# A change to a kernel

A Trainium2 kernel in raw Bass. Each change is traced through the code before it is run; then its result is given, and at the end why.

## The inputs

From the reference program:

~~~python
D_MODEL = 1024
BATCH = 1
SEQ = 128
DEPTH = 2
DEC_BATCH = 1
DEC_SEQ = 1024
PAST_LEN = 128
GRID_W = 64
HEAD_DIM = 64
H_ATTN = 6
KV_ATTN = 2
H_MLSTM = 4
H_NBHD = 6
D_FF = 4 * D_MODEL
Q_BLOCK = 128
MLSTM_CHUNK = 64
NA_ROWS = 8
NA_COLS = 16
ROPE_THETA = 10000.0
EPS = 1e-6
N_MOD = 6
W_ATTN = H_ATTN * HEAD_DIM
W_KV = KV_ATTN * HEAD_DIM
W_MLSTM = H_MLSTM * HEAD_DIM
W_NBHD = H_NBHD * HEAD_DIM
MIX_WIDTH = W_ATTN + W_MLSTM + W_NBHD
N_GATES = 4 * H_MLSTM
IN_SPLITS = (W_ATTN, W_KV, W_KV, W_MLSTM, W_MLSTM, W_MLSTM, W_MLSTM, N_GATES, W_NBHD, W_NBHD, W_NBHD)
IN_WIDTH = sum(IN_SPLITS)
kernel_name = "hybrid_diffusion_gqa_mlstm_natten_step"
~~~

The reference program's inputs, by name, type and shape:

~~~text
x_prompt: float32 [1, 128, 1024]
x_sample: float32 [1, 1024, 1024]
c: float32 [1, 1024]
cache_k_attn: float32 [1, 2, 128, 2, 64]
cache_v_attn: float32 [1, 2, 128, 2, 64]
cache_k_nbhd: float32 [1, 2, 128, 6, 64]
cache_v_nbhd: float32 [1, 2, 128, 6, 64]
state_mlstm_C: float32 [1, 2, 2, 4, 64, 64]
state_mlstm_n: float32 [1, 2, 2, 4, 64]
state_mlstm_m: float32 [1, 2, 2, 4]
c_ctx: float32 [1024]
w_ada: float32 [2, 1024, 6144]
b_ada: float32 [2, 6144]
g_pre_mix: float32 [2, 1024]
g_post_mix: float32 [2, 1024]
g_pre_ffn: float32 [2, 1024]
g_post_ffn: float32 [2, 1024]
w_in: float32 [2, 1024, 2832]
q_norm_attn: float32 [2, 64]
k_norm_attn: float32 [2, 64]
mlstm_gate_bias: float32 [2, 16]
mlstm_out_norm: float32 [2, 4, 64]
nbhd_rel_bias: float32 [2, 6, 15, 31]
w_out: float32 [2, 1024, 1024]
w_ffn_up: float32 [2, 1024, 4096]
w_ffn_down: float32 [2, 4096, 1024]
~~~

## The kernel

This version passes the check below. Parts that the changes do not touch are left out, as marked.

~~~python
from contextlib import ExitStack
import concourse.bass as bass
import concourse.mybir as mybir
import numpy as np
ALU = mybir.AluOpType
ACT = mybir.ActivationFunctionType
AX = mybir.AxisListType
F32 = mybir.dt.float32
F32R = mybir.dt.float32r
P = 128
D = 1024
KD = D // P
DEPTH = 2
LAT = 8
NT = LAT + 1
PROMPT = LAT
TOK = NT * P
PROMPT_SLOT = 8
CTX_SLOT = 9
NSLOT = 10
HD = 64
GRID_W = 64
ROWS = 16
NA_ROWS = 8
NA_COLS = 16
# ... lines 26 to 35 left out
N_CTX = P
TABLE_AT = (0, N_CTX + 3 * P, 2 * N_CTX + 5 * P)
TABLE = 3 * N_CTX + 7 * P
CW = 3 * P
# ... lines 40 to 47 left out
    index = np.full((P, TABLE), (2 * NA_ROWS - 1) * (2 * NA_COLS - 1), np.int64)
# ... lines 49 to 64 left out
    ident = np.eye(P, dtype=f)
# ... lines 66 to 70 left out
    for half, x in enumerate((pos // GRID_W, pos % GRID_W)):
# ... lines 72 to 88 left out
    spread = np.zeros((P, P), f)
# ... lines 90 to 108 left out
        self.eng, self.sem, self.n = eng, sem, 0
# ... lines 110 to 113 left out
def build(nc, I, O):
    sems = {}
    with ExitStack() as ctx:
        sem_stack = ExitStack()
        dve_step = act_step = pool_step = None
        def sem(name):
            if name not in sems:
                sems[name] = sem_stack.enter_context(nc.semaphore(name))
            return sems[name]
        def open_section():
            nonlocal dve_step, act_step, pool_step
            dve_step = Steps(nc.vector, sem("dve_steps"))
            act_step = Steps(nc.scalar, sem("act_steps"))
            pool_step = Steps(nc.gpsimd, sem("pool_steps"))
        def close_section():
            numbers = sorted(s.num for s in sems.values())
            first = 0
            for i, n in enumerate(numbers):
                if i + 1 == len(numbers) or numbers[i + 1] != n + 1:
                    nc.all_engine_barrier(sems_to_clear=range(numbers[first], n + 1))
                    first = i + 1
            sem_stack.close()
            sems.clear()
        names = {}
        def sb(name, shape, stack=ctx, dtype=F32):
            names[name] = names.get(name, 0) + 1
            return stack.enter_context(nc.sbuf_tensor(f"{name}_{names[name]}", shape, dtype))
# ... lines 141 to 144 left out
        ps = ctx.enter_context(nc.psum_tensor("ps", [P, 8, 512], F32))
        psf = ps[:, :, :].rearrange("p b n -> p (b n)")
# ... lines 147 to 160 left out
        og_dram = dram("b_output_gate", (P, NT * 256))
        ident = sb("ident_sb", [P, P])
# ... lines 163 to 179 left out
        mix = sb("mix", [P, NT, D])
        mix_flat = mix[:, :, :].rearrange("p t n -> p (t n)")
        mix_turned = mix_flat[:, 0:6 * TOK].rearrange("p (k n) -> p k n", n=TOK)
# ... lines 183 to 186 left out
        ring_at = nc.sbuf_base
# ... lines 188 to 193 left out
        outside = rows_at_lo2[:, 0:TABLE]
# ... lines 195 to 204 left out
        a_V = gate_flat[:, 2304:3584].rearrange("p (t n) -> p t n", n=P)
        a_ctx_k = gate_flat[:, 3584:3712]
        late_stores = ctx.enter_context(nc.semaphore("late_stores"))
        mix_r = nc.alloc_sbuf_tensor_at("mix_rounded", [P, NT, D], F32R, offset=mix_at)
        stack_at = aligned(nc.sbuf_base)
        def rounded_at(name, shape, offset):
            return nc.alloc_sbuf_tensor_at(name, shape, F32R, offset=offset)
        def plain_at(name, n, offset):
            return nc.alloc_sbuf_tensor_at(name, [P, n], F32, offset=offset)
        a_KH = rounded_at("a_kT_high", [P, 2, NSLOT * P], stack_at)
        a_KL = rounded_at("a_kT_low", [P, 2, NSLOT * P], stack_at + 4 * 2560)
        A_KEEPS = 2 * 2560
        C_SET = 2 * TOK + 3 * 2560 + NSLOT * P
        second = plain_at("c_second_set", C_SET, stack_at)
        c_sets = [
            (rounded_at("c_q0", [P, 2, TOK], hT_at + 4 * 6 * TOK), rounded_at("c_k_high0", [P, 2, NSLOT * P], w_raw_at),
             rounded_at("c_k_low0", [P, 2, NSLOT * P], ring_at + 4 * 3584), gate_flat[:, 0:1280], ring_flat[:, 0:2560]),
            (rounded_at("c_q1", [P, 2, TOK], stack_at), rounded_at("c_k_high1", [P, 2, NSLOT * P], stack_at + 4 * 2304),
             rounded_at("c_k_low1", [P, 2, NSLOT * P], stack_at + 4 * 4864), second[:, 7424:8704], second[:, 8704:11264]),
        ]
        c_sets.append(c_sets[0][:4] + (gate_flat[:, 1280:3840],))
        c_sets = [(q, kh, kl, v.rearrange("p (t n) -> p t n", n=P), t.rearrange("p (j n) -> p j n", j=2)) for q, kh, kl, v, t in c_sets]
# ... lines 227 to 257 left out
            def _(sp):
                for k, t in (("ident", ident[:, :]), ("causal", causal_given), ("row_select", select_given),
                             ("chunk_tables", chunk_tables[:, :]),
                             ("bias_select", bias_select[:, :, :])):
                    sp.dma_start(t, I[k]).then_inc(sem("constants_loaded"), 16)
                sp.wait_ge(sem("constants_loaded"), 5 * 16)
            @block.gpsimd
            def _(pool):
                pool.memset(ones[:, :], 1.0)
                pool.memset(small[:, :], 0.0)
                pool.memset(minus_half[:, :], -0.5)
            @block.scalar
            def _(act):
                act.dma_start(condT[:, :, :], I["condT"]).then_inc(sem("cond_loaded"), 16)
                act.wait_ge(sem("cond_loaded"), 16)
                act.activation(cond_e[:, :, :], condT[:, :, 0:2], ACT.Exp, scale=-1.0).then_inc(sem("cond_exp"), 1)
            @block.vector
            def _(dve):
                step = Steps(dve, sem("silu_steps"))
                dve.wait_ge(sem("cond_exp"), 1)
                step(dve.tensor_scalar(cond_e[:, :, :], cond_e[:, :, :], 1.0, None, ALU.add))
                step(dve.reciprocal(cond_e[:, :, :], cond_e[:, :, :]))
                step(dve.tensor_tensor(condT[:, :, 0:2], condT[:, :, 0:2], cond_e[:, :, :], ALU.mult))
                dve.wait_ge(sem("constants_loaded"), 5 * 16)
                step(dve.tensor_copy(ident_r[:, :], ident[:, :]))
                step(dve.tensor_copy(causal[:, :, :], causal_given))
                step(dve.tensor_copy(row_select[:, :, :, :], select_given))
        close_section()
        for l in range(DEPTH):
            w_in = I["w_in"][l].rearrange("(k p) n -> p k n", p=P)
            def load_output_weights(sp, k, loaded):
                w_out, slot = I["w_out"][l], w_raw[:, k % 3, :]
                if k % KD < 3:
                    sp.dma_start(slot[half(0)], w_out[k % KD * HD:(k % KD + 1) * HD, :]).then_inc(loaded, 16)
                    sp.dma_start(slot[half(1)], w_out[(3 + k % KD) * HD:(4 + k % KD) * HD, :]).then_inc(loaded, 16)
# ... lines 293 to 302 stand in the diff
                    sp.dma_start(kl[half(j), j].bitcast(F32), c_kl_dram[pair, j]).then_inc(loaded, 16)
                sp.dma_start(v[:, 0:NT, :], c_v_dram[pair]).then_inc(loaded, 16)
                sp.dma_start(v[:, CTX_SLOT, :], I["cache_v_nbhd"][l, :, pair * P:(pair + 1) * P]).then_inc(loaded, 16)
            C_LOADS, C_TABLE_LOADS = 6 * 16, 2 * 16
# ... lines 307 to 317 left out
            def mask_tables(pool, pair, done):
                for j in range(2):
                    a = pool.tensor_tensor(c_sets[pair][4][:, j, :], c_sets[pair][4][:, j, :], outside, ALU.add)
                a.then_inc(done, 1)
# ... lines 322 to 336 left out
                def sem(self, name):
                    return sem(f"{self.tag}_{name}")
# ... lines 339 to 435 left out
                        def _(sp):
                            for c in range(mods.ring):
                                mods.load(sp, c)
                            mods.load_rows(sp)
                            for t in range(NT):
                                if t == AHEAD:
                                    for c in range(mods.ring, mods.n * KD):
                                        mods.load(sp, c)
                                sp.dma_start(x[:, t, :], x_tile(t, x_given)).then_inc(sem(f"in_x_loaded{t}"), 16)
                            for p in range(3):
                                load_projection(sp, l, p, sem("next_w_loaded"))
                            sp.wait_ge(sem("next_w_loaded"), 16 * 4)
                        @block.tensor
                        def _(pe):
                            for v in range(2):
                                for k in range(KD):
                                    mods.multiply_piece(pe, v * KD + k)
                                mods.add_bias(pe, v)
                            for v in range(2):
                                mods.turn_row(pe, v)
                            for t in range(NT):
                                pe.wait_ge(sem("in_normed"), t + 1)
                                if t >= 2:
                                    pe.wait_ge(sem("in_modulated_dve"), t - 1)
                                    pe.wait_ge(sem("in_modulated_act"), t - 1)
                                for k in range(KD):
                                    mm = pe.transpose(turned_to(t, k), x[:, t, k * P:(k + 1) * P], ident[:, :])
                                mm.then_inc(sem("in_turned"), 1)
# ... lines 464 to 491 left out
                        def _(pool):
                            mods.clear_rows(pool)
                            for t in range(NT):
                                pool.wait_ge(sem("in_squared"), t + 1)
                                pool_step(pool.tensor_scalar(rstd[:, t:t + 1], ssq[:, t:t + 1], 1.0 / D, EPS, ALU.mult, ALU.add))
                                pool.tensor_tensor(rstd[:, t:t + 1], rstd[:, t:t + 1], minus_half[:, 0:1], ALU.pow).then_inc(sem("in_rstd"), 1)
# ... lines 498 to 516 left out
            def half(j):
                return slice(j * HD, (j + 1) * HD)
            def high_parts(act, src, q=None, k=None, scale=1.0):
                for j in range(2):
                    if q is not None:
                        a = act.mul(q[half(j), j], src[half(j)], scale)
                    else:
                        act.copy(k[half(j), j], src[half(j)])
                        a = act.copy(k[half(1 - j), j], src[half(j)])
                return a
            def low_parts(dve, src, q=None, k=None, k_low=None, scale=1.0):
                for j in range(2):
                    if q is not None:
                        a = dve.scalar_tensor_tensor(q[half(1 - j), j], src[half(j)], scale, q[half(j), j].bitcast(F32), ALU.mult, ALU.subtract)
                    else:
                        a = dve.tensor_tensor(k_low[half(j), j], src[half(j)], k[half(j), j].bitcast(F32), ALU.subtract)
                return a
            def unit_operands(q, k, k_low, j, segments):
                return (q[:, j], [(k[:, j, a:z], k_low[:, j, a:z], c) for a, z, c in segments])
# ... lines 536 to 550 stand in the diff
# ... lines 551 to 558 left out
# ... lines 559 to 577 stand in the diff
# ... lines 578 to 586 left out
                    def apply(p):
                        pair = (2 * p, 2 * p + 1)
                        nk = units[2 * p]["n"] // P
# ... lines 590 to 594 left out
                        for k in range(nk):
                            for j, i in enumerate(pair):
                                pe.matmul(out_p(p)[half(j), :], units[i]["v"][k], PT[:, i % 4, k * P:(k + 1) * P],
                                          start=(k == 0), stop=(k == nk - 1))
                        pe.wait_ge(rden_spread, p + 1)
# ... lines 600 to 611 stand in the diff
# ... lines 612 to 617 left out
                def scalar(act):
# ... lines 619 to 634 left out
                    for p in range(nu // 2):
# ... lines 636 to 639 left out
# ... lines 640 to 645 stand in the diff
                        u = units[i]
# ... lines 647 to 660 left out
                    for p in range(nu // 2):
# ... lines 662 to 664 left out
# ... lines 665 to 670 stand in the diff
                return tensor, scalar, vector
            def strip_attention(tag, units, own):
                nu = len(units)
                n_keys = 4 * P
                P_sb = sb(f"{tag}_probs", [P, 4, n_keys], own)
                PT = sb(f"{tag}_probsT", [P, 2, n_keys], own)
                spread, rden_T = c_spread, c_rden_T
# ... lines 678 to 767 left out
                def vector(dve):
# ... lines 769 to 797 left out
                    for p in range(nu // 2):
# ... lines 799 to 803 left out
                        if p >= 1:
# ... lines 805 to 816 stand in the diff
                C_FIRST = first_job[NA + NB]
                scaled = [NA + NB + c for c in range(9) if c % 3 == 2]
                split_jobs = [q for q, (kind, p, n) in enumerate(jobs) if kind == "piece" and p >= NA + NB and (p - NA - NB) % 3]
                turns, place_of = [], {}
# ... lines 821 to 832 left out
# ... lines 833 to 838 stand in the diff
                    cos = sb("cos_sb", [P, LAT, HD], own)
                    sin = sb("sin_sb", [P, LAT, HD], own)
# ... lines 841 to 844 left out
                    work = sb("p_work", [P, 2560 + 4 * CW + 3 * CW], own)
# ... lines 846 to 858 left out
                    OG = mix[:, :, 512:784]
# ... lines 860 to 893 left out
# ... lines 894 to 899 stand in the diff
                        return ps[:, 4 + i % 2, 0:CW]
                    def stage_of(q):
                        return stage[:, staged.index(q) % 4, :]
# ... lines 903 to 911 left out
                    with nc.Block() as block:
                        @block.sync
                        def _(sp):
# ... lines 915 to 918 left out
                                    sp.wait_ge(sem("p_evicted"), q + 1)
# ... lines 920 to 923 left out
                                    sp.wait_ge(sem("p_turned_copied"), i + 1)
                                    to = (b_k_dram if p < NA + 2 else b_v_dram)[:, 3 * n:3 * n + 3, (p - NA) % 2 * P:(p - NA) % 2 * P + P]
                                    sp.dma_start(to, stage_t[:, i % 3, :].rearrange("t (a c) -> t a c", a=3)).then_inc(sem(f"p_turned_stored{i % 3}"), 16)
                            def store_piece(p):
# ... lines 928 to 930 left out
                                elif p >= NA + NB:
                                    c = p - NA - NB
                                    pair, stored = c // 3, sem(f"p_strips_stored{c % 2}")
                                    if c % 3 == 0:
                                        sp.wait_ge(sem("p_turned_copied"), place_of["rows", (pair, 2)] + 1)
                                        v = strips[:, (c + 1) % 2, 1, :].rearrange("p (t n) -> p t n", n=P)
# ... lines 937 to 943 stand in the diff
                                        store_c_queries(sp, pair, high, low, last)
                                    else:
                                        store_c_keys(sp, pair, high, low, 0, TOK, last)
                                        sp.wait_ge(sem("p_turned_copied"), place_of["prompt", pair] + 1)
# ... lines 948 to 959 left out
                            for p in range(len(pieces)):
                                if p + 3 < len(pieces):
                                    sp.wait_ge(sem("piece_lo"), p + 1)
                                    load_projection(sp, l, p + 3, sem(f"p_loaded{p % 3}"))
                                if p == 4:
                                    sp.wait_ge(sem("b_gates_cleared"), 1)
                                    for d in range(2):
                                        sp.dma_start(m_in[32 * d:32 * d + 4, 0:1], I["state_m"][l, d]).then_inc(sem("b_m0_loaded"), 16)
                                    sp.wait_ge(sem("c_ctx_low"), 3)
                                    for pair in range(3):
# ... lines 970 to 975 stand in the diff
                                    sp.dma_start(O["new_v_attn"][l], a_V[:, PROMPT_SLOT, :]).then_inc(sem("p_rest_stored"), 16)
                                    sp.wait_ge(sem("b_stabiliser_done"), 1)
                                    for d in range(2):
# ... lines 979 to 986 stand in the diff
                            sp.wait_ge(sem("p_k_stored"), 3 * 16)
                            for s in range(4):
                                sp.wait_ge(sem(f"p_stage_stored{s}"), 16 * sum(1 for x, q in enumerate(staged) if x % 4 == s and keeps_columns(jobs[q][1])))
                            for s in range(3):
                                sp.wait_ge(sem(f"p_turned_stored{s}"), 16 * sum(1 for i in range(3 * NA, len(turned_jobs)) if i % 3 == s))
# ... lines 992 to 997 stand in the diff
                                if q >= 4:
                                    pe.wait_ge(sem("p_evicted"), q - 3)
                                if q - 4 in split_jobs:
                                    pe.wait_ge(sem("p_lowered"), split_jobs.index(q - 4) + 1)
                            def columns(q, p, n):
                                if n == 0:
                                    pe.wait_ge(sem("piece_lo"), p + 1)
# ... lines 1005 to 1011 left out
                                mm.then_inc(sem("p_projected"), 1)
# ... lines 1013 to 1021 left out
                                mm.then_inc(sem("p_projected"), 1)
                            def turn(i, what, x):
                                if i >= 2:
                                    pe.wait_ge(sem("p_turned_copied"), i - 1)
                                if what == "job":
                                    pe.wait_ge(sem("p_evicted"), x + 1)
                                    blocks = [stage_of(x)[:, m * P:(m + 1) * P] for m in range(3)]
# ... lines 1029 to 1035 stand in the diff
                                    blocks = [k_prompt]
                                for m, block_ in enumerate(blocks):
                                    mm = pe.transpose(turned_to(i)[:, m * P:(m + 1) * P], block_, ident[:, :])
# ... lines 1039 to 1047 left out
                                    pe.wait_ge(sem("a_keys_low"), e - 1)
                                elif e == 0:
                                    pe.wait_ge(sem("b_columns_copied"), 1)
                                    pe.wait_ge(sem("a_rotated"), NT)
# ... lines 1052 to 1067 left out
                            def turn_columns():
                                pe.wait_ge(sem("b_rows_ready"), 1)
                                for q in range(4):
                                    pe.transpose(ps[:, 6, q * P:(q + 1) * P], in_order[:, q, :], ident[:, :])
                                for d in range(2):
                                    r = slice(64 * d, 64 * d + 64)
# ... lines 1074 to 1079 stand in the diff
                                else:
# ... lines 1081 to 1092 left out
                                elif q == AT_LIMITS:
# ... lines 1094 to 1099 stand in the diff
                                if p >= 3:
                                    act.wait_ge(sem(f"p_loaded{p % 3}"), 16 * projection_loads(p))
# ... lines 1102 to 1108 stand in the diff
                                if kind == "gates":
                                    act.copy(OG[:, p, :], bank(q, 272)).then_inc(sem("p_evicted"), 1)
                                elif p < NA + NB:
                                    x = staged.index(q)
                                    if x >= 4 and staged[x - 4] in turned_jobs:
                                        act.wait_ge(sem("p_turned"), turned_jobs.index(staged[x - 4]) + 1)
                                    if stage_stores_before(x):
                                        act.wait_ge(sem(f"p_stage_stored{x % 4}"), 16 * stage_stores_before(x))
                                    act.mul(stage_of(q), bank(q, CW), SCALE if NA <= p < NA + 2 else 1.0).then_inc(sem("p_evicted"), 1)
# ... lines 1118 to 1121 left out
                                        act.wait_ge(sem("a_rotated"), NT)
# ... lines 1123 to 1132 left out
                                    a.then_inc(sem("p_evicted"), 1)
# ... lines 1134 to 1137 left out
                            def take_turned(i, what, x):
# ... lines 1139 to 1143 left out
                                    act.copy(k_natural, turned_to(i)[:, 0:P]).then_inc(sem("p_turned_copied"), 1)
# ... lines 1145 to 1148 left out
                                    act.copy(to, rows).then_inc(sem("p_turned_copied"), 1)
# ... lines 1150 to 1163 left out
                                act.copy(to, rows).then_inc(sem("p_turned_copied"), 1)
                            def keys_high(e):
                                act.wait_ge(sem("a_keys_turned"), e + 1)
# ... lines 1167 to 1172 stand in the diff
                            act.copy(og_hi[:, :, :], og_raw).then_inc(sem("og_hi"), 1)
                            for q, (kind, p, n) in enumerate(jobs):
# ... lines 1175 to 1180 left out
                                if q in AT_CTX:
                                    pair = AT_CTX.index(q)
                                    act.wait_ge(sem("c_ctx_turned"), pair + 1)
# ... lines 1184 to 1189 stand in the diff
                                    act.activation(e1, e1, ACT.Ln, bias=1.0).then_inc(sem("b_gate_ln"), 1)
                                elif q == AT_EXP:
# ... lines 1192 to 1195 left out
                                    act.activation(dec, dec, ACT.Exp).then_inc(sem("b_exponentials"), 1)
# ... lines 1197 to 1208 stand in the diff
                                slot = w_raw[:, p % 3, :]
                                pool_step(pool.tensor_scalar(slot, slot, SCALE, None, ALU.mult))
                                pool.sem_inc(sem("p_w_scaled"), 1)
# ... lines 1212 to 1223 left out
                            for t in range(NT + 2):
# ... lines 1225 to 1227 left out
                                        pool.wait_ge(sem("a_rotated"), u - 1)
# ... lines 1229 to 1232 left out
                                    pool.wait_ge(sem("p_turned_copied"), 3 * NA - 2 + t // 3)
# ... lines 1234 to 1241 left out
                                if t == NT - 2:
                                    piece_low(NA + 2)
                            for p in range(NA + 3, len(pieces)):
# ... lines 1245 to 1250 stand in the diff
                            dve.wait_ge(sem("a_rotary_loaded"), 32)
# ... lines 1252 to 1260 left out
                                    dve.sem_inc(sem("a_rotated"), 1)
# ... lines 1262 to 1270 left out
                                dve.sem_inc(sem("a_rotated"), 1)
# ... lines 1272 to 1282 left out
                            dve.wait_ge(sem("p_evicted"), GATES_DONE)
# ... lines 1284 to 1350 left out
                            dve.sem_inc(sem("b_columns_copied"), 1)
# ... lines 1352 to 1354 left out
                                dve.wait_ge(sem("p_evicted"), q + 1)
# ... lines 1356 to 1361 left out
                                a.then_inc(sem("p_lowered"), 1)
# ... lines 1363 to 1368 left out
                                dve.sem_inc(sem("b_output_gate"), 1)
                            for q in range(C_FIRST, len(jobs)):
# ... lines 1371 to 1374 left out
                                if q in AT_KEYS:
                                    e = AT_KEYS.index(q)
# ... lines 1377 to 1439 stand in the diff
                    units = []
                    for pair in range(3):
                        Q, KH, KL, V, tables = c_sets[pair]
                        for s in [PROMPT] + list(range(LAT)):
                            for j in range(2):
                                strip = slice(s * P, (s + 1) * P)
                                out = mix_turned[:, 3 + pair, :]
                                if s == PROMPT:
                                    segments, vs, nk, table, out = [(s * P, (s + 1) * P, 0)], [s], P, None, out[:, strip]
                                else:
                                    first, end = strip_window(s)
                                    nk = N_CTX + (end - first) * P
                                    segments = [(CTX_SLOT * P, (CTX_SLOT + 1) * P, 0), (first * P, end * P, N_CTX)]
                                    vs = [CTX_SLOT] + list(range(first, end))
# ... lines 1454 to 1456 left out
                                q, keys = unit_operands(Q[:, :, strip], KH, KL, j, segments)
# ... lines 1458 to 1816 left out
                                sp.wait_ge(sem("piece_lo"), i - 2)
# ... lines 1818 to 1842 left out
                                    sp.wait_ge(sem("piece_lo"), N_PIECES - 2 + p)
# ... lines 1844 to 1880 left out
                                pe.wait_ge(sem("piece_lo"), s + 1)
# ... lines 1882 to 1897 left out
                                pe.wait_ge(sem("piece_lo"), s + 1)
# ... lines 1899 to 1912 left out
                                pe.wait_ge(sem("piece_lo"), s + 1)
# ... lines 1914 to 2025 left out
                                pool.tensor_tensor(w_lo[:, i % 3, :], raw[:, i % 3, :], w_hi[:, i % 3, :].bitcast(F32), ALU.subtract).then_inc(sem("piece_lo"), 1)
# ... lines 2027 to 2103 left out
            open_section()
            if l == 0:
# ... lines 2106 to 2115 stand in the diff
            close_section()
            open_section()
# ... lines 2118 to 2138 left out
    index, _ = neighbourhood_tables()
# ... lines 2140 to 2171 left out
~~~

## The check

Each version is built for the chip and then run in the instruction-level simulator with its race detector on. The run must end, and the outputs must be finite and agree with the reference within bounds. A version can fail by a data race, a semaphore race, a deadlock, NaN or inf, wrong values, a read of memory that it has not written, or a refusal by the build. The simulator fills memory that was never written with NaN and refuses most reads of bytes that still belong to an earlier tile.

## Change 1, to the kernel above

~~~diff
--- before.py
+++ after.py
@@ -293,10 +293,15 @@
                 else:
                     r = 640 + (k % KD - 3) * P if k % KD < 6 else 384 + (k % KD - 6) * P
                     sp.dma_start(slot, w_out[r:r + P, :]).then_inc(loaded, 16)
-            def load_c(sp, pair, loaded, tables_loaded):
-                q, kh, kl, v, tables = c_sets[pair]
+            def load_c_tables(sp, pair, tables_loaded):
+                tables = c_sets[pair][4]
                 for j in range(2):
                     sp.dma_start(tables[:, j, :], I["bias_tables"][l, 2 * pair + j]).then_inc(tables_loaded, 16)
+            def load_c(sp, pair, loaded, tables_loaded):
+                load_c_tables(sp, pair, tables_loaded)
+                load_c_operands(sp, pair, loaded)
+            def load_c_operands(sp, pair, loaded):
+                q, kh, kl, v, _ = c_sets[pair]
                 sp.dma_start(q[:, :, :].bitcast(F32), c_q_dram[pair].rearrange("j p t -> p j t")).then_inc(loaded, 16)
                 sp.dma_start(kh[:, :, :].bitcast(F32), c_kh_dram[pair].rearrange("j p t -> p j t")).then_inc(loaded, 16)
                 for j in range(2):
@@ -536,15 +541,20 @@
             def clear_low(pool, k_low):
                 for j in range(2):
                     pool_step(pool.memset(k_low[half(1 - j), j].bitcast(F32), 0.0))
-            def attention(tag, units, own, n_keys):
+            def attention(tag, units, queries, n_turned, at, n_keys, counts):
                 nu = len(units)
                 P_sb = hflat[:, 0:2 * n_keys].rearrange("p (a n) -> p a n", a=2)
                 PT = hflat[:, 2 * n_keys:6 * n_keys].rearrange("p (a n) -> p a n", a=4)
-                spread = sb(f"{tag}_rden_spread", [P, 2, 2, HD], own)
-                rden_T = sb(f"{tag}_rdenT", [P, 2, P], own)
+                work = plain_at(f"{tag}_work_{l}", 4 * P, at)
+                spread = work[:, 0:2 * P].rearrange("p (a j d) -> p a j d", a=2, j=2)
+                rden_T = work[:, 2 * P:4 * P].rearrange("p (a n) -> p a n", a=2)
                 nmax = small[:, 64:68]
                 den = small[:, 68:72]
                 rden = small[:, 72:76]
+                def q_turned(i):
+                    return ps[:, (2, 4)[(i - n_turned) % 2], 0:3 * P].rearrange("p (m n) -> p m n", m=3)
+                def turned_in(p):
+                    return [i for i in (n_turned + 2 * p, n_turned + 2 * p + 1) if i < NT]
                 groups, count = [], [0, 0]
                 for i, u in enumerate(units):
                     g0 = []
@@ -559,19 +569,35 @@
                 turned, out_done = sem(f"{tag}_probs_turned"), sem(f"{tag}_out_done")
                 rden_spread, rden_turned, rden_copied = sem(f"{tag}_rden_spread"), sem(f"{tag}_rden_turned"), sem(f"{tag}_rden_copied")
                 def S(i, a, b):
-                    return psf[:, i % 2 * 1536 + a:i % 2 * 1536 + b]
+                    at = i % 2 * 1536
+                    if units[i]["n"] == P:
+                        at = (1, 5)[i % 2] * 512
+                    return psf[:, at + a:at + b]
                 def PTp(i, k, z):
                     at = (i % 2 * 3 + k // 3) * 512 + k % 3 * P
                     return psf[:, at:at + (z - k) * P]
                 def out_p(p):
-                    return ps[:, 6 + p % 2, 0:P]
+                    return ps[:, 6 + p % 2, p % 2 * 2 * P:p % 2 * 2 * P + P]
                 def rden_p(p):
-                    return ps[:, 6 + p % 2, P:2 * P]
+                    return ps[:, 6 + p % 2, p % 2 * 2 * P + P:p % 2 * 2 * P + 2 * P]
                 def tensor(pe):
+                    def turn_queries(i):
+                        if i >= n_turned + 2:
+                            pe.wait_ge(sem("a_q_low"), i - 1)
+                        for m in range(3):
+                            mm = pe.transpose(q_turned(i)[:, m, :], mix[:, i - 1, m * P:(m + 1) * P], ident[:, :])
+                        mm.then_inc(sem("a_q_turned"), 1)
                     def scores(i):
-                        if i >= 2:
+                        if i == 0:
+                            pe.wait_ge(sem("p_evicted"), counts["bank1"] + 1)
+                            pe.wait_ge(sem("p_lowered"), counts["bank1_split"])
+                        elif i == 1:
+                            pe.wait_ge(sem("p_turned_copied"), counts["turns"] - 1)
+                        else:
                             for gi, e, n, a, b in units[i - 2]["groups"]:
                                 pe.wait_ge(copied[e], n)
+                        if i % 6 == 0:
+                            pe.wait_ge(sem("a_q_low"), NT if i else 1)
                         stacked = units[i]["q"]
                         for k_hi, k_lo, c0 in units[i]["keys"]:
                             at = S(i, c0, c0 + k_hi.shape[1])
@@ -600,12 +626,19 @@
                         pe.transpose(rden_p(p), spread[:, p % 2, :, :].rearrange("p j d -> p (j d)"), ident[:, :]).then_inc(rden_turned, 1)
                     scores(0)
                     scores(1)
+                    pe.wait_ge(sem("p_evicted"), counts["jobs"])
+                    pe.wait_ge(sem("p_lowered"), counts["split"])
+                    pe.wait_ge(sem("p_turned_copied"), counts["turns"])
                     for p in range(nu // 2):
                         turn(2 * p)
                         turn(2 * p + 1)
                         for i in (2 * p + 2, 2 * p + 3):
                             if i < nu:
                                 scores(i)
+                        for i in turned_in(p):
+                            turn_queries(i)
+                        if p == 0:
+                            pe.wait_ge(sem("a_q_low"), n_turned)
                         apply(p)
                 def copy_groups(eng, e, i):
                     for gi, ge, n, a, b in units[i]["groups"]:
@@ -640,6 +673,9 @@
                         for i in (2 * p + 2, 2 * p + 3):
                             if i < nu:
                                 exp(i)
+                        for i in turned_in(p):
+                            act.wait_ge(sem("a_q_turned"), i + 1)
+                            high_parts(act, q_turned(i), q=queries(i)).then_inc(sem("a_q_high"), 1)
                     take_rden(nu // 2 - 1)
                 def vector(dve):
                     def maximum(i):
@@ -665,6 +701,11 @@
                         for i in (2 * p + 2, 2 * p + 3):
                             if i < nu:
                                 maximum(i)
+                        for i in turned_in(p):
+                            dve.wait_ge(sem("a_q_high"), i + 1)
+                            low_parts(dve, q_turned(i), q=queries(i)).then_inc(sem("a_q_low"), 1)
+                        if p == 1:
+                            dve.wait_ge(sem("p_og_stored"), 16)
                         if p >= 1:
                             output(p - 1)
                     output(nu // 2 - 1)
@@ -805,12 +846,17 @@
                             output(p - 1)
                     output(nu // 2 - 1)
                 return tensor, scalar, vector
-            def project():
+            def project_and_attend():
                 pieces = PIECES
                 NA, NB = len(A_PIECES), len(B_PIECES)
                 jobs = [("piece", p, n) for p in range(NA) for n in range(3)] + [("gates", t, 0) for t in range(NT)]
-                jobs += [("piece", p, n) for p in range(NA, len(pieces)) for n in range(3)]
+                jobs += [("piece", p, n) for p in range(NA, len(pieces) - 2) for n in range(3)]
+                KEY_PIECE, QUERY_PIECE = len(pieces) - 2, len(pieces) - 1
+                jobs += [("piece", p, n) for p, n in ((KEY_PIECE, 0), (KEY_PIECE, 1), (QUERY_PIECE, 0), (QUERY_PIECE, 1), (KEY_PIECE, 2), (QUERY_PIECE, 2))]
                 first_job = [jobs.index(("piece", p, 0)) for p in range(len(pieces))]
+                last_job = [jobs.index(("piece", p, 2)) for p in range(len(pieces))]
+                LO0_FREE = jobs.index(("piece", QUERY_PIECE, 0)) + 1
+                AT_QUERIES = (57, len(jobs) - 3, len(jobs) - 3, len(jobs) - 2, len(jobs) - 1)
                 GATES_DONE = 3 * NA + NT
                 staged = [q for q, (kind, p, n) in enumerate(jobs) if kind == "piece" and p < NA + NB]
                 turned_jobs = [q for q, (kind, p, n) in enumerate(jobs) if kind == "piece" and p < NA + 4]
@@ -833,6 +879,7 @@
                 AT_CTX = (3, 6, 9)
                 AT_KEYS = (46, 49, 52, 55)
                 KEY_TILES = ((0, 1, 2), (3, 4, 5), (6, 7, 8), (CTX_SLOT,))
+                TILES = [PROMPT] + list(range(LAT))
                 with ExitStack() as own:
                     og_hi = sb("p_og_hi", [P, KD, 272], own, F32R)
                     og_lo = sb("p_og_lo", [P, KD, 272], own, F32R)
@@ -894,6 +941,26 @@
                     MT_high = rounded_at(f"b_stabiliser_high_{l}", [P, P], gate_at + 4 * (NT * 24 + 256))
                     MT_low = rounded_at(f"b_stabiliser_low_{l}", [P, P], gate_at + 4 * (NT * 24 + 256 + P))
                     FORWARD, BACKWARD = slice(0, 64), slice(64, P)
+                    q_ring = rounded_at(f"a_q_ring_{l}", [P, 4, 2, 3, P], ring_at)
+                    q_own = rounded_at(f"a_q_own_{l}", [P, 5, 2, 3, P], stack_at + 4 * A_KEEPS)
+                    after_queries = stack_at + 4 * (A_KEEPS + 5 * 6 * P)
+                    def queries(i):
+                        return q_ring[:, i - 1] if 1 <= i <= 4 else q_own[:, max(0, i - 4)]
+                    units = []
+                    for i, t in enumerate(TILES):
+                        for g_, n in ((g_, n) for g_ in range(3) for n in range(2)):
+                            if t == PROMPT:
+                                segments, vs, nk = [(t * P, (t + 1) * P, 0)], [t], P
+                            else:
+                                segments = [(0, 512, 0), (512, 1024, 512), (CTX_SLOT * P, (CTX_SLOT + 1) * P, 1024)]
+                                vs, nk = list(range(LAT)) + [CTX_SLOT], 9 * P
+                            q, keys = unit_operands(queries(i)[:, :, g_, :], a_KH, a_KL, n, segments)
+                            units.append({"q": q, "keys": keys, "n": nk, "v": [a_V[:, x, half(n)] for x in vs], "tile": i,
+                                          "out": mix_turned[:, g_, t * P:(t + 1) * P]})
+                    counts = {"jobs": len(jobs), "split": len(split_jobs), "turns": len(turns),
+                            "bank1": max(q for q in range(len(jobs)) if q % 4 == 1)}
+                    counts["bank1_split"] = sum(1 for q in split_jobs if q <= counts["bank1"])
+                    attend_tensor, attend_scalar, attend_vector = attention("attn_a", units, queries, len(AT_QUERIES), after_queries, 9 * P, counts)
                     def bank(q, n):
                         return ps[:, q % 4, 0:n]
                     def turned_to(i):
@@ -937,7 +1004,7 @@
                                         sp.dma_start(c_v_dram[pair], v).then_inc(stored, 16)
                                         sp.dma_start(O["new_v_nbhd"][l, :, pair * P:(pair + 1) * P], v[:, PROMPT, :]).then_inc(stored, 16)
                                         return
-                                    sp.wait_ge(sem("p_lowered"), split_jobs.index(first_job[p]) + 3)
+                                    sp.wait_ge(sem("p_lowered"), split_jobs.index(last_job[p]) + 1)
                                     last = late_stores if p + 1 == len(pieces) else stored
                                     high, low = (strips_r[:, (c + 1) % 2, a, :].bitcast(F32) for a in range(2))
                                     if c % 3 == 2:
@@ -970,6 +1037,9 @@
                                         store_c_keys(sp, pair, ctx_hi[:, pair, :].bitcast(F32), ctx_lo[:, pair, :].bitcast(F32), TOK, P, sem("c_ctx_stored"))
                                 if p >= 1:
                                     store_piece(p - 1)
+                                if p == NA + NB + 6:
+                                    sp.wait_ge(sem("b_output_gate"), NT)
+                                    sp.dma_start(og_dram.rearrange("p (t n) -> p t n", t=NT), OG[:, :, 0:256]).then_inc(sem("p_og_stored"), 16)
                                 if p == NA + NB + 2:
                                     sp.wait_ge(sem("a_rotated"), NT)
                                     sp.dma_start(O["new_k_attn"][l], mix[:, PROMPT, 384:512]).then_inc(sem("p_rest_stored"), 16)
@@ -979,8 +1049,6 @@
                                         sp.dma_start(O["new_m"][l, d], m_out[32 * d:32 * d + 4, PROMPT:NT]).then_inc(sem("p_rest_stored"), 16)
                                         for part, rows in enumerate((MT_high, MT_low)):
                                             sp.dma_start(stabiliser_dram[part, d].rearrange("t h s -> (t h) s"), rows[64 * d:64 * d + 36, :].bitcast(F32)).then_inc(sem("p_rest_stored"), 16)
-                            sp.wait_ge(sem("b_output_gate"), NT)
-                            sp.dma_start(og_dram.rearrange("p (t n) -> p t n", t=NT), OG[:, :, 0:256]).then_inc(late_stores, 16)
                             store_piece(len(pieces) - 1)
                             sp.wait_ge(sem("p_rest_stored"), 8 * 16)
                             sp.wait_ge(sem("c_ctx_stored"), 18 * 16)
@@ -992,6 +1060,15 @@
                             for s in range(2):
                                 sp.wait_ge(sem(f"p_strips_stored{s}"), 16 * sum(strip_stores(c) for c in range(s, 8, 2)))
                             sp.wait_ge(sem("a_ctx_loaded"), 32)
+                            sp.wait_ge(sem("p_og_stored"), 16)
+                            sp.wait_ge(sem("b_columns_copied"), 1)
+                            sp.wait_ge(sem("attn_a_scores_ready"), 1)
+                            sp.dma_start(outside, I["outside"]).then_inc(sem("c_tables_loaded"), 16)
+                            load_c_operands(sp, 0, sem("c_loaded"))
+                            sp.wait_ge(sem("attn_a_scores_ready"), 6 * 5)
+                            load_c_tables(sp, 0, sem("c_tables_loaded"))
+                            sp.wait_ge(sem("c_loaded"), C_LOADS)
+                            sp.wait_ge(late_stores, 64 * (l + 1))
                         @block.tensor
                         def _(pe):
                             def free(q):
@@ -1029,7 +1106,7 @@
                                 elif what == "rows":
                                     pair, e = x
                                     c = 3 * pair
-                                    pe.wait_ge(sem("p_evicted"), first_job[NA + NB + c] + 3)
+                                    pe.wait_ge(sem("p_evicted"), last_job[NA + NB + c] + 1)
                                     blocks = [strips[:, (c + 1) % 2, 0, (3 * e + m) * P:(3 * e + m + 1) * P] for m in range(3)]
                                 else:
                                     pe.wait_ge(sem("k_prompt_copied"), x + 1)
@@ -1074,6 +1151,12 @@
                                     if d == 1:
                                         pe.wait_ge(sem("b_columns_turned"), 1)
                                     pe.matmul(ps[:, 7, 64 + d * 64:64 + d * 64 + 4 * NT], ones[r, :], dec_placed[r, :], start=True, stop=True).then_inc(sem("b_columns_turned"), 1)
+                            def turn_queries(i):
+                                if i >= 2:
+                                    pe.wait_ge(sem("a_q_low"), i - 1)
+                                for m in range(3):
+                                    mm = pe.transpose(ps[:, 6 + i % 2, m * P:(m + 1) * P], mix[:, TILES[i], m * P:(m + 1) * P], ident[:, :])
+                                mm.then_inc(sem("a_q_turned"), 1)
                             for q, (kind, p, n) in enumerate(jobs):
                                 if kind == "gates":
                                     gates(q, p)
@@ -1094,6 +1177,11 @@
                                     spread_limits()
                                 elif q == AT_COLUMNS:
                                     turn_columns()
+                                for i, at in enumerate(AT_QUERIES):
+                                    if at == q:
+                                        turn_queries(i)
+                            pe.wait_ge(sem("a_low_cleared"), 1)
+                            attend_tensor(pe)
                         @block.scalar
                         def _(act):
                             def piece_high(p):
@@ -1102,7 +1190,7 @@
                                 if p in scaled:
                                     act.wait_ge(sem("p_w_scaled"), scaled.index(p) + 1)
                                 if p >= 2:
-                                    act.wait_ge(sem("p_projected"), first_job[p - 2] + 3)
+                                    act.wait_ge(sem("p_projected"), last_job[p - 2] + 1)
                                 act.copy(w_hi[:, p % 2, :], w_raw[:, p % 3, :]).then_inc(sem("piece_hi"), 1)
                             def evict(q, kind, p, n):
                                 act.wait_ge(sem("p_projected"), q + 1)
@@ -1167,6 +1255,9 @@
                                 n = len(KEY_TILES[e]) * P
                                 at = KEY_TILES[e][0] * P
                                 high_parts(act, ps[:, 6 + e % 2, 0:n], k=a_KH[:, :, at:at + n]).then_inc(sem("a_keys_high"), 1)
+                            def queries_high(i):
+                                act.wait_ge(sem("a_q_turned"), i + 1)
+                                high_parts(act, ps[:, 6 + i % 2, 0:384].rearrange("p (m n) -> p m n", m=3), q=queries(i)).then_inc(sem("a_q_high"), 1)
                             piece_high(0)
                             piece_high(1)
                             act.wait_ge(sem("og_loaded"), 16)
@@ -1184,6 +1275,11 @@
                                     act.copy(ctx_hi[:, pair, :], ps[:, 6, 0:P]).then_inc(sem("c_ctx_high"), 1)
                                 if q in AT_KEYS:
                                     keys_high(AT_KEYS.index(q))
+                                for i, at in enumerate(AT_QUERIES):
+                                    if at == q:
+                                        if i:
+                                            act.wait_ge(sem("p_projected"), LO0_FREE)
+                                        queries_high(i)
                                 if q == AT_LOG:
                                     act.wait_ge(sem("b_gate_abs"), 1)
                                     act_step(act.activation(e1, e1, ACT.Exp, scale=-1.0))
@@ -1197,12 +1293,13 @@
                                 elif AT_SIGMOID <= q < AT_SIGMOID + NT:
                                     t = q - AT_SIGMOID
                                     act.activation(OG[:, t, 0:256], OG[:, t, 0:256], ACT.Exp, scale=-1.0).then_inc(sem("b_sigmoid_exp"), 1)
+                            attend_scalar(act)
                         @block.gpsimd
                         def _(pool):
                             def piece_low(p):
                                 pool.wait_ge(sem("piece_hi"), p + 1)
                                 if p >= 2:
-                                    pool.wait_ge(sem("p_projected"), first_job[p - 2] + 3)
+                                    pool.wait_ge(sem("p_projected"), last_job[p - 2] + 1)
                                 pool.tensor_tensor(w_lo[:, p % 2, :], w_raw[:, p % 3, :], w_hi[:, p % 2, :].bitcast(F32), ALU.subtract).then_inc(sem("piece_lo"), 1)
                             def scale_query(p):
                                 pool.wait_ge(sem(f"p_loaded{p % 3}"), 16 * projection_loads(p))
@@ -1245,6 +1342,14 @@
                                 if p + 1 in scaled:
                                     scale_query(p + 1)
                                 piece_low(p)
+                            pool.wait_ge(sem("piece_lo"), len(pieces))
+                            pool.wait_ge(sem("a_rotated"), NT)
+                            clear_low(pool, a_KL)
+                            pool.sem_inc(sem("a_low_cleared"), 1)
+                            pool.wait_ge(sem("attn_a_scores_ready"), 1)
+                            clear_low(pool, c_sets[0][2])
+                            pool.wait_ge(sem("c_tables_loaded"), 16 + C_TABLE_LOADS)
+                            mask_tables(pool, 0, sem("c_tables_ready"))
                         @block.vector
                         def _(dve):
                             dve.wait_ge(sem("a_g_loaded"), 8 * 16)
@@ -1377,63 +1482,11 @@
                                     n, at = len(KEY_TILES[e]) * P, KEY_TILES[e][0] * P
                                     dve.wait_ge(sem("a_keys_high"), e + 1)
                                     low_parts(dve, ps[:, 6 + e % 2, 0:n], k=a_KH[:, :, at:at + n], k_low=a_KL[:, :, at:at + n]).then_inc(sem("a_keys_low"), 1)
-            def mixer_a():
-                TILES = [PROMPT] + list(range(LAT))
-                with ExitStack() as own:
-                    sb("a_keys_stay", [P, A_KEEPS], own)
-                    Q = sb("a_qT", [P, 2, 3, TOK], own, F32R)
-                    KH, KL, V = a_KH, a_KL, a_V
-                    with nc.Block() as block:
-                        @block.sync
-                        def _(sp):
-                            sp.wait_ge(late_stores, 80 * (l + 1))
-                        @block.tensor
-                        def _(pe):
-                            for i, t in enumerate(TILES):
-                                if i >= 4:
-                                    pe.wait_ge(sem("a_q_low"), i - 3)
-                                for m in range(3):
-                                    mm = pe.transpose(ps[:, i % 4, m * P:(m + 1) * P], mix[:, t, m * P:(m + 1) * P], ident[:, :])
-                                mm.then_inc(sem("a_q_turned"), 1)
-                        @block.scalar
-                        def _(act):
-                            for i, t in enumerate(TILES):
-                                act.wait_ge(sem("a_q_turned"), i + 1)
-                                high_parts(act, ps[:, i % 4, 0:384].rearrange("p (m n) -> p m n", m=3), q=Q[:, :, :, t * P:(t + 1) * P]).then_inc(sem("a_q_high"), 1)
-                        @block.gpsimd
-                        def _(pool):
-                            clear_low(pool, KL)
-                            clear_low(pool, c_sets[0][2])
-                        @block.vector
-                        def _(dve):
-                            for i, t in enumerate(TILES):
-                                dve.wait_ge(sem("a_q_high"), i + 1)
-                                low_parts(dve, ps[:, i % 4, 0:384].rearrange("p (m n) -> p m n", m=3), q=Q[:, :, :, t * P:(t + 1) * P]).then_inc(sem("a_q_low"), 1)
-                    units = []
-                    for t in [PROMPT] + list(range(LAT)):
-                        for g_, n in ((g_, n) for g_ in range(3) for n in range(2)):
-                            if t == PROMPT:
-                                segments, vs, nk = [(t * P, (t + 1) * P, 0)], [t], P
-                            else:
-                                segments = [(0, 512, 0), (512, 1024, 512), (CTX_SLOT * P, (CTX_SLOT + 1) * P, 1024)]
-                                vs, nk = list(range(LAT)) + [CTX_SLOT], 9 * P
-                            q, keys = unit_operands(Q[:, :, g_, t * P:(t + 1) * P], KH, KL, n, segments)
-                            units.append({"q": q, "keys": keys, "n": nk, "v": [V[:, x, half(n)] for x in vs],
-                                          "out": mix_turned[:, g_, t * P:(t + 1) * P]})
-                    tensor, scalar, vector = attention("attn_a", units, own, 9 * P)
-                    with nc.Block() as block:
-                        block.tensor(tensor)
-                        block.scalar(scalar)
-                        block.vector(vector)
-                        @block.sync
-                        def _(sp):
-                            sp.dma_start(outside, I["outside"]).then_inc(sem("c_tables_loaded"), 16)
-                            load_c(sp, 0, sem("c_loaded"), sem("c_tables_loaded"))
-                            sp.wait_ge(sem("c_loaded"), C_LOADS)
-                        @block.gpsimd
-                        def _(pool):
-                            pool.wait_ge(sem("c_tables_loaded"), 16 + C_TABLE_LOADS)
-                            mask_tables(pool, 0, sem("c_tables_ready"))
+                                for i, at in enumerate(AT_QUERIES):
+                                    if at == q:
+                                        dve.wait_ge(sem("a_q_high"), i + 1)
+                                        low_parts(dve, ps[:, 6 + i % 2, 0:384].rearrange("p (m n) -> p m n", m=3), q=queries(i)).then_inc(sem("a_q_low"), 1)
+                            attend_vector(dve)
             def mixer_c():
                 with ExitStack() as own:
                     sb("c_second_set_stays", [P, C_SET], own)
@@ -2106,10 +2159,7 @@
                 input_norm()
                 close_section()
                 open_section()
-            project()
-            close_section()
-            open_section()
-            mixer_a()
+            project_and_attend()
             close_section()
             open_section()
             mixer_c()
~~~

### Trace

1. Hunk by hunk.
- `load_c` splits into `load_c_tables` and `load_c_operands`.
- `attention` puts `spread`/`rden_T` at `at`, adds in-attention query turns in banks 2 and 4, and moves scores of 128-key units to banks 1/5 and out/rden columns within banks 6/7.
- `scores`/`tensor` gain waits on `p_evicted`, `p_lowered`, `p_turned_copied`, `a_q_low`; `scalar` and `vector` gain query copies.
- `project_and_attend` reorders the last six jobs and adds `last_job`, `LO0_FREE`, `AT_QUERIES`, `q_ring`, `q_own`.
- SP moves the gate store to `p_og_stored`, adds the C loads, and waits for `late_stores` at 64.
- PE, ACT and DVE gain `turn_queries`, `queries_high` and a lowering in banks `6 + i % 2`; Pool gains clears and masks. `mixer_a` goes.

2. Numbers. The A columns are 384+128+128 = 640, five pieces of 128. B has q, k, v of 256, six pieces; the output gate is in the 272-wide gate jobs. C has nine pieces. So NA=5, NB=6, 20 pieces, 69 jobs. Gates are jobs 15 to 23, B is 24 to 41, and `C_FIRST` is 42. The C jobs run V 42-44, K 45-47, Q 48-50, V 51-53, K 54-56, Q 57-59, V 60-62. The tail is 63 (K,0), 64 (K,1), 65 (Q,0), 66 (Q,1), 67 (K,2), 68 (Q,2). `AT_QUERIES` is (57, 66, 66, 67, 68). `split_jobs` holds the K and Q jobs, not 51-53 or 60-62.

3. `load_c` split: same transfers. `c_tables_loaded` gets 16 from `outside` and 32 from the tables; Pool waits for 16+32. Closed.

4. `late_stores`: the gate store supplied one 16 of the old 80. It now goes to `p_og_stored`, so 64 per layer remains. The count agrees.

5. Attention banks. Jobs use `q % 4`; the last bank 1 job is 65, and `scores(0)` waits for `p_evicted` 66 and `bank1_split`. `scores(1)` uses bank 5 and waits for `turns - 1`, which requires the last turn to be in bank 4. Turns by the printed kinds are 27 jobs, 9 rows and 3 prompts, 39; index 38 is bank 4. This holds if the list is that, though its construction is left out.

6. In-attention queries. p=0 turns i=5 (bank 2) and 6 (bank 4); p=1 turns 7 and 8 after `a_q_low` 6 and 7. Prompt units 0 to 5 use S banks 1/5, PT banks 0/3 and out banks 6/7, so 2 and 4 are free. `scores(6)` takes banks 0-2 after `wait_ge(sem("a_q_low"), NT if i else 1)` gives 9. Closed. `apply(0)` enters banks 6/7 only after `a_q_low` 5. Closed.

7. Do outputs destroy query sources? `output(0)` first writes flat column 1024 of `mix`, tile 1's query. DVE reaches it at p=1 after lowering i=8, whose high copy followed every query transpose. The gate columns are protected by `dve.wait_ge(sem("p_og_stored"), 16)`. Closed.

8. The C loads. `attn_a_scores_ready` 1 follows job 68 on PE, and MATMULs complete in program order, so `hT` reads are over. Tables 0 take ring words 0 to 2560, where `q_ring` lies; the wait is 30, covering units of tiles 0 to 4. `q_ring` serves i=1 to 4. It closes if the increment is one per unit, whose line is left out.

9. First query turn, i=0 at q=57. PE writes `ps[:, 6 + i % 2, ...]`, bank 6, and `if i >= 2` gives it no wait of its own. Who last read bank 6? Key turn e uses bank `6 + e % 2`: e=2 at job 52 uses bank 6, and e=3 at job 55 uses bank 7. ACT reads bank 6 in `keys_high(2)`, then DVE reads it in `low_parts(dve, ps[:, 6 + e % 2, 0:n], ...)`, signalling `a_keys_low` 3.

10. Does something make PE wait for that DVE read before query 0? The key turn has `pe.wait_ge(sem("a_keys_low"), e - 1)`; at e=3 this asks for 2, the reads of e=0 and 1. The next PE–DVE link is `free(q)`: `if q - 4 in split_jobs: pe.wait_ge(sem("p_lowered"), ...)`.
- q=54: job 50 is split, so its lowering is waited for. DVE does that before its q=52 step.
- q=55, 56, 57: jobs 51, 52, 53 are V jobs, so there is no wait.
- q=58: job 54 is waited for, which would cover e=2, but it comes after `turn_queries(0)`.

11. Could ACT carry the order? `free(57)` asks for `p_evicted` 54, so ACT's own bank 6 read is behind it. Strip reuse at job 54 involves c=2, lowered through job 50. `piece_lo` comes from Pool after `piece_hi`, `p_projected` and the loads; none carries DVE's e=2 signal. The incrementer of `k_prompt_copied` is left out, so it is not relied on. The printed lines leave the PE write and DVE read of bank 6 unordered. The PSUM page says two engines in the same bank and quadrant at once is a collision, not arbitrated by the hardware.

12. Is query 1 at 66 covered in bank 7? e=3's DVE read is at 55, and `free(63)` waits for the lowering of 59. It is ordered. Queries 2 to 4 wait for `a_q_low`.

13. `q_ring` writes from q=66. `LO0_FREE` is 66, meaning jobs 0 to 65 done, yet key piece 18 uses slot 0 and its third job is 67; query piece 19 uses slot 1 until job 68. If the ring's first 3072 words hold `w_lo` or `w_hi`, as the name suggests, ACT overwrites weights still being read. The layout lines are left out, so this remains a second suspicion. `q_own[0]` against `p_work` is likewise undecidable here.

14. Remaining places. Key operands: `a_q_low` 1 from DVE follows its e=3 lowering at 55, so scores see complete keys. Pool's `a_low_cleared` follows its last `piece_lo` and `a_rotated`, and PE waits for it. No waiting cycle is visible: SP's `store_piece(18)` at p=19 needs job 67 lowered, which of SP needs only loads and stores already issued.

15. Forecast: the first fault expected is the unordered bank 6 pair, PE's query 0 transposes at job 57 against DVE's lowering of key group 2. The possible `q_ring` overlap would be the same kind. A left-out wait could still save either, so the forecast is a data race with some doubt.

Verdict before the run: it fails with a data race (chance of passing: 24 in 100).

### Result

The version failed with a data race.

~~~text
PsumBankConflict: PSUM bank conflict (core 0): PE WRITE(ps) and the earlier DVE READ(ps) both use PSUM bank 6, partitions 0-31, and nothing orders them: the earlier instruction is DVE instruction #206 and engine PE is only synchronized with DVE instructions through #199.
Prior Instruction I-5924 : DVE TensorTensor wait:S[a_keys_high]>=3 out=[dt.float32r@a_kT_low_55_set+768:[[2560, 64], [1, 384]]] in=[dt.float32@ps_set+3072:[[4096, 64], [1, 384]], dt.float32@a_kT_high_54_set+768:[[2560, 64], [1, 384]]] op=AluOpType.subtract 
Current Instruction I-2559 :  PE Matmult out=[dt.float32@ps_set+3072:[[4096, 128], [1, 128]]] in=[dt.float32@ident_sb_1_set:[[128, 128], [1, 128]], dt.float32@mix_1_set+8192:[[9216, 128], [1, 128]]] start_tensor_calc=True stop_tensor_calc=True is_transpose=True tile_size=(128, 128) tile_position=(0, 0) 
~~~

## Trying a fix

Steps 9 and 10 found it: PE's bank 6 write is query 0's transpose; DVE #206 is the key-group-2 lowering, beyond #199. The first two query turns need `a_keys_low` 3 and 4. Step 13's likely sibling, `LO0_FREE`, would have to cover job 67, slot 0's last reader, if the ring's first 3072 words hold `w_lo` or `w_hi`.

~~~diff
--- before.py
+++ after.py
@@ -856,5 +856,5 @@
                 first_job = [jobs.index(("piece", p, 0)) for p in range(len(pieces))]
                 last_job = [jobs.index(("piece", p, 2)) for p in range(len(pieces))]
-                LO0_FREE = jobs.index(("piece", QUERY_PIECE, 0)) + 1
+                LO0_FREE = last_job[KEY_PIECE] + 1
                 AT_QUERIES = (57, len(jobs) - 3, len(jobs) - 3, len(jobs) - 2, len(jobs) - 1)
                 GATES_DONE = 3 * NA + NT
@@ -1155,4 +1155,6 @@
                                 if i >= 2:
                                     pe.wait_ge(sem("a_q_low"), i - 1)
+                                else:
+                                    pe.wait_ge(sem("a_keys_low"), i + 3)
                                 for m in range(3):
                                     mm = pe.transpose(ps[:, 6 + i % 2, m * P:(m + 1) * P], mix[:, TILES[i], m * P:(m + 1) * P], ident[:, :])
~~~

DVE raises `a_keys_low` to 3 and 4 at jobs 52 and 55, before it needs either query, so the new PE waits close banks 6 and 7 without a cycle. `LO0_FREE` becomes 68: ACT stalls at job 66 until PE finishes job 67, which PE issues before query 3. A left-out turn could upset that order. The left-out layout of the ring and of `p_work` may still hide a second race. Chance of passing: 54 in 100.

The patched version passed the check.

The run confirms that the bank 6 pair is now ordered; the patched version was not run on a chip. It adds more order than needed: "The first two query turns need `a_keys_low` 3 and 4" is false for query 1, which `free(63)` already orders. The `LO0_FREE` hunk guesses at left-out layout lines and was not tested alone; it gives up overlap of ACT's queries 1 and 2 with job 67.

## Why change 1 failed

The deciding rule is the Trainium skill's PSUM page: two engines in one bank and quadrant at once collide, and the hardware does not arbitrate. Before the change, `mixer_a` turned the queries in a later section, after `close_section()` with its `all_engine_barrier`. A chip could report `PSUM_COLLISION` and return wrong data if the accesses overlapped; neither version was run on one. The message shows both at `ps_set+3072`, so a PE write that came first would also replace key values that DVE had still to read.

The trace in hindsight. The forecast was right, and steps 9 and 10 decided it. Step 12 holds too, so the patched version's wait for i=1 is redundant. Step 13's suspicion about `q_ring` stays unconfirmed: no message named it, and the passing run, with `LO0_FREE` moved to 68, cannot tell whether 66 was too early. Printed lines do show that 66 added no order there if ACT evicts job 66 first, since `evict` waits for 67; the order inside that loop is left out. Steps 5, 8 and 13 lean on left-out lines, as they say; step 11 names one and does not rely on it.

To carry over. When new work reuses a PSUM bank inside a running pipeline, check that its first trips are ordered, by a wait of their own or an earlier one, after the last access by every other engine to the same bank and quadrants, since a guard such as `if i >= 2` covers only its own later trips.
